# A change to a kernel

A Trainium2 kernel in raw Bass. Each change is traced through the code before it is run; then its result is given, and at the end why.

## The inputs

From the reference program:

~~~python
D_MODEL = 1024
BATCH = 1
SEQ = 256
DEPTH = 1
HEAD_DIM = 64
DIL_GROUPS = ((128, 1), (512, 4), (2048, 16))
N_DIL_GROUPS = 3
A_HEADS_PER_GROUP = 4
A_HEADS = N_DIL_GROUPS * A_HEADS_PER_GROUP
A_WIDTH = A_HEADS * HEAD_DIM
A_OUT = A_HEADS_PER_GROUP * HEAD_DIM
SB_HEADS = 8
SB_WIDTH = SB_HEADS * HEAD_DIM
BLOCK = 128
ROPE_THETA = 10000.0
MEM_LEN = 256
X_HEADS = 4
X_HEAD_DIM = 128
X_WIDTH = X_HEADS * X_HEAD_DIM
D_FF = ((8 * D_MODEL // 3 + 127) // 128) * 128
CONV_WIDTH = 3
EPS = 1e-6
IN_COLS = 3 * A_WIDTH + 3 * SB_WIDTH + 2 * D_MODEL
DEPTH_2 = 2
CHUNK = 64
D_POOL = D_MODEL // 4
POOL_WINDOWS = (2, 4, 8, 16)
N_POOL_GROUPS = len(POOL_WINDOWS)
POOL_GROUP = D_POOL // N_POOL_GROUPS
D_GMLP = 3 * D_MODEL // 8
GMLP_HEADS = 4
GMLP_HEAD_DIM = D_GMLP // GMLP_HEADS
GMLP_BLOCK = 128
D_CONV = D_MODEL - D_POOL - D_GMLP
CONV_WIDTH_2 = 31
D_MIX = D_POOL + D_GMLP + D_CONV
D_IN = D_POOL + 2 * D_GMLP + 2 * D_CONV
D_FF_2 = 2816
N_EXPERTS = 8
TOP_K = 2
def setup_inputs(seed=0):
    out = dict(first_inputs(seed))
    for name, value in second_inputs(seed + 1).items():
        if name != "x":
            out[name + "_2"] = value
    return out
def setup_inputs(seed=0):
    import zlib
    import numpy as np
    out = dict(_drawn_inputs(seed))
    spreads = {}
    factors = {'b_gate': 8.0,
     'ln_x_g': 4.219,
     'ln_mem_g': 7.967,
     'ln_ffn_g': 6.452,
     'conv_b': 8.0,
     'gm_norm_g_2': 3.542,
     'conv_ln_b_2': 3.648,
     'conv_pw_b_2': 2.989}
    for name, (base, spread) in spreads.items():
        noise = np.random.default_rng([zlib.crc32(name.encode()), seed]).standard_normal(out[name].shape)
        drawn = base * np.exp(spread * noise) if base else spread * noise
        out[name] = __import__('jax').numpy.asarray(drawn.astype(out[name].dtype))
    for name, factor in factors.items():
        out[name] = (out[name] * factor).astype(out[name].dtype)
    return out
~~~

## The kernel

This version passes the check below. Parts that the changes do not touch are left out, as marked.

~~~python
from contextlib import ExitStack
import numpy as np
import concourse.bass as bass
from concourse import mybir
F = mybir.dt.float32
FR = mybir.dt.float32r
I32 = mybir.dt.int32
ALU = mybir.AluOpType
ACT = mybir.ActivationFunctionType
AX = mybir.AxisListType.X
CAP = 128
NEG = -1.0e30
# ... lines 13 to 60 left out
        for to in range(256):
# ... lines 62 to 85 left out
    def op(self, fn, *waits, inc=True):
        self.wait(*waits)
        if inc:
            self.n += 1
            self.items.append(lambda e: fn(e).then_inc(self.sem, 1))
        else:
            self.items.append(fn)
        return (self.sem, self.n)
# ... lines 94 to 111 left out
class Banks:
    def __init__(self, banks):
        self.aps, self.free, self.order, self.at = banks, [[] for _ in banks], list(range(len(banks))), 0
    def use(self, order):
        self.order, self.at = list(order), 0
# ... lines 117 to 120 left out
def program(nc, x, mem, consts, w, out, cap):
    ctx = ExitStack()
    with ctx:
        def sem(name):
            return ctx.enter_context(nc.semaphore(name))
        def at(name, shape, off, dt=F):
            n = int(np.prod(shape[1:])) * 4
            assert off + n <= nc.sbuf_usable_end, (name, off, n)
            return nc.alloc_sbuf_tensor_at(name, shape, dt, offset=off)
        arena = nc.sbuf_bytes_remaining() if callable(nc.sbuf_bytes_remaining) else nc.sbuf_bytes_remaining
        base = nc.sbuf_usable_end - arena
        base += -base % 32
        KB = 1024
        splitH = [at(f"splitH{i}", [128, 2048], base + 16 * KB * i, FR) for i in range(3)]
        splitL = [at(f"splitL{i}", [128, 2048], base + 16 * KB * i + 8 * KB, FR) for i in range(3)]
        b0 = base + 48 * KB
        raw = [at(f"raw{i}", [128, 2048], b0 + 8 * KB * i) for i in range(5)]
        splitH.append(at("splitH3", [128, 2048], b0 + 24 * KB, FR))
# ... lines 139 to 146 stand in the diff
        cb = at("cb", [128, 256], b0)
        prm = at("prm", [128, 512], b0 + KB)
        sm = at("sm", [128, 256], b0 + 3 * KB)
        ph = b0 + 4 * KB
        ident, ones = cb[:, 0:128], cb[:, 128:256]
        banks = [ctx.enter_context(nc.psum_tensor(f"bank{i}", [128, 512], F)) for i in range(8)]
        ps = Banks(banks)
        pe, act, dve, pool, sp = (Queue(sem(n)) for n in ("s_pe", "s_act", "s_dve", "s_pool", "s_sp"))
        engines = [pe, act, dve, pool]
        def fence():
            toks = [q.now() for q in engines]
            for q in engines:
                q.wait(*[t for t in toks if t[1]])
            return [t for t in toks if t[1]]
# ... lines 161 to 246 left out
        class Weights:
            def __init__(self, between):
# ... lines 249 to 254 left out
                self.ready = {}
# ... lines 256 to 296 left out
            def split_half(self, q):
# ... lines 298 to 300 left out
                a = act.op(lambda e: e.activation(h[:, o], r[:, o], ACT.Copy), landed)
                d = dve.op(lambda e: e.tensor_tensor(l[:, o], r[:, o], h[:, o].bitcast(F), ALU.subtract), a, landed)
                self.halves[q] = [a, d]
                if q == 1:
                    self.user[0] = 0
                    self.ready[0] = self.halves[0] + self.halves[1]
                    self.slots[s] = (r, self.slots[s][1], self.ready[0])
# ... lines 308 to 312 left out
            def begin_split(self):
# ... lines 314 to 324 left out
                a = act.op(lambda e: e.activation(h[:, 0:size], r[:, 0:size], ACT.Copy), self.landed[n], over)
                def residual():
# ... lines 327 to 329 left out
                    self.ready[n] = [a, d]
# ... lines 331 to 338 left out
            def take(self, key, depth=None):
# ... lines 340 to 349 left out
                return v[0], v[1], self.ready[n], n
# ... lines 351 to 362 left out
            return e.matmul(o, ll, rh, start=False, stop=stop)
        def chunks_of(product, kcs, by, ready, *waits):
            if by is None or not pe.news([by[b] for _, b in kcs]):
                def f(e):
                    for q, (a, b) in enumerate(kcs):
                        last = product(e, q, a, b)
                    return last
                return pe.op(f, ready, *waits)
            for q, (a, b) in enumerate(kcs):
                t = pe.op(lambda e, q=q, a=a, b=b: product(e, q, a, b), ready, by[b], *waits)
            return t
        def wstat(W_, o, nH, nL, m, kcs, start, stop, *waits, by=None):
            H, L, ready, _ = W_
            def product(e, q, a, b):
# ... lines 377 to 382 stand in the diff
                return mm3(e, o, nH[:, b, tb * 128:(tb + 1) * 128], nL[:, b, tb * 128:(tb + 1) * 128],
                           H[:, a, cols[0]:cols[1]], L[:, a, cols[0]:cols[1]],
                           start and q == 0, stop and q == len(kcs) - 1)
            return chunks_of(product, kcs, by, ready, *waits)
        def k8(t):
            return t[:, :].rearrange("p (c n) -> p c n", c=8)
        nAH, nAL, nBH, nBL = k8(RAH), k8(RAL), k8(RBH), k8(RBL)
        def split_from_psum(h, l, src, *waits, scale=None):
            a = act.op(lambda e: e.activation(h, src, ACT.Copy) if scale is None else
                       e.activation(h, src, ACT.Identity, scale=scale), *waits)
            if scale is None:
                d = dve.op(lambda e: e.tensor_tensor(l, src, h.bitcast(F), ALU.subtract), a, *waits)
            else:
                d = dve.op(lambda e: e.scalar_tensor_tensor(l, src, scale, h.bitcast(F), ALU.mult,
# ... lines 397 to 405 left out
        def newton(cols, t):
# ... lines 407 to 412 left out
            for _ in range(3):
# ... lines 414 to 440 left out
        def unit_rows(src, scr, r, tr):
            got = {}
            for q, c0, c1 in ((dve, 0, 256), (act, 640, 1024), (dve, 256, 640)):
                ts = []
                for tb in range(2):
# ... lines 446 to 448 left out
                    else:
                        ts.append(act.op(lambda e, tb=tb, c0=c0, c1=c1: e.activation(
                            scr[:, tb, c0:c1], src[:, tb, c0:c1], ACT.Copy, scale=r[:, tb:tb + 1]), tr[tb]))
# ... lines 452 to 454 left out
        def norm_cols(scr, ts, gname, g0, H, L, *waits, ks=range(8)):
            got = []
            for k in ks:
                b = ps.take()
                def f(e, b=b, k=k):
                    for tb in range(2):
                        last = e.transpose(banks[b][:, tb * 128:tb * 128 + 128],
                                           scr[:, tb, k * 128:(k + 1) * 128], ident)
                    return last
                t = pe.op(f, ts[k], ps.free[b])
                g = split_from_psum(H[:, k, :], L[:, k, :], banks[b][:, 0:256], t, *waits,
# ... lines 466 to 469 left out
        def norm_T(src, scr, gname, g0, H, L, slot, *waits):
            ts = norm_rows(src, scr, slot, *waits)
            got = norm_cols(scr, ts, gname, g0, H, L, *waits)
# ... lines 473 to 482 left out
        def param_loads(which, row, eng):
            loads = []
            for name, k in which:
# ... lines 486 to 498 left out
        def cload(t, first, last, eng=None):
# ... lines 500 to 528 left out
        def over_columns(R, D, td, *waits):
            b = ps.take()
            def f(e):
                for tb in range(2):
                    last = e.matmul(banks[b][:, 128 * tb:128 * tb + 128], ones, D[:, tb, :], start=True, stop=True)
                return last
            t = pe.op(f, td, lc, ps.free[b])
            tR = act.op(lambda e: e.activation(R[:, :], banks[b][:, 0:256], ACT.Copy), t, *waits)
# ... lines 537 to 540 left out
            def f(e):
                for tb in range(2):
                    last = e.transpose(banks[b][:, tb * 128:tb * 128 + 128], src[:, tb, k * 128:(k + 1) * 128], ident)
                return last
            return b, pe.op(f, ps.free[b], lc, *waits)
        def split_rows(bt, gname, H, L, k):
            b, t = bt
            g = split_from_psum(H[:, k, :], L[:, k, :], banks[b][:, 0:256], t, tprm, scale=pcol(gname, k))
# ... lines 549 to 561 left out
        tprm.append(act.op(lambda e, b=b: e.activation(prm[:, 0:16], banks[b][:, 0:16], ACT.Copy), t))
        ps.free[b] = list(tprm)
        turned += [turn_rows(X, k, lx) for k in range(2, 7)]
        nx = [split_rows(turned[k], "ln_mix_g", nAH, nAL, k) for k in range(4)]
        turned.append(turn_rows(X, 7, lx))
        W.split_half(0)
        nx += [split_rows(turned[k], "ln_mix_g", nAH, nAL, k) for k in range(4, 8)]
# ... lines 569 to 573 left out
        def other_params():
            b = ps.take()
            def f(e):
                for i in range(4):
                    last = e.transpose(banks[b][:, i * 128:(i + 1) * 128], stage[:, i, :], ident)
                return last
            t = pe.op(f, rest, ps.free[b])
            tp = act.op(lambda e: e.activation(prm[:, 16:512], banks[b][:, 16:512], ACT.Copy), t)
# ... lines 582 to 592 left out
        yTH = at("yTH", [128, 6, 256], ph + 60 * KB, FR)
        yTL = at("yTL", [128, 6, 256], ph + 66 * KB, FR)
        all8 = [(k, k) for k in range(8)]
        def evac(dst, src, *waits, eng=act):
            if eng is act:
                return act.op(lambda e: e.activation(dst, src, ACT.Copy), *waits)
# ... lines 599 to 615 left out
        Wt = W.take("qk", 1)
# ... lines 617 to 619 left out
        for ks in (all8[:4], all8[4:]):
            pair_t = [wstat(first, banks[pair[m]][:, 0:256], nAH, nAL, m, ks, ks[0][0] == 0, ks[0][0] == 4,
                            ps.free[pair[m]], by=parts) for m in range(2)]
# ... lines 623 to 635 left out
        for unit in range(2, 12):
# ... lines 637 to 639 left out
            t = wstat(Wt, banks[b][:, 0:256], nAH, nAL, unit % 2, all8, True, True, ps.free[b], by=nx)
# ... lines 641 to 668 left out
        def put(dstf, toks, r, tr):
            def g(tb, src, t):
                toks.append(act.op(lambda e: e.activation(dstf(tb), src, ACT.Copy, scale=r[:, tb:tb + 1]), t, tr[tb]))
# ... lines 672 to 674 left out
        for s, _ in enumerate(v_proj("va", 512, put(lambda tb: vA[:, tb, 0:512], va_t, rx, trx), nAH, nAL, nx)):
# ... lines 676 to 685 left out
        Wt = W.take("va2")
        for tb in range(2):
            b = ps.take()
            t = tstat(Wt, banks[b][:, 0:256], nAH, nAL, tb, all8, (0, 256), True, True, ps.free[b])
            va_t.append(act.op(lambda e, b=b, tb=tb: e.activation(
                vA[:, tb, 512:768], banks[b][:, 0:256], ACT.Copy, scale=rx[:, tb:tb + 1]), t, trx[tb]))
# ... lines 692 to 697 left out
        def fill_b():
            for s in range(4):
                Wt = W.take("qkb")
                for m in range(2):
                    u = 2 * s + m
                    b = ps.take()
                    t = wstat(Wt, banks[b][:, 0:256], nAH, nAL, m, all8, True, True, ps.free[b])
# ... lines 705 to 710 left out
            yield from v_proj("vb", 512, put(lambda tb: vB[:, tb, :], vb_t, rx, trx), nAH, nAL, nx)
# ... lines 712 to 726 left out
        def attn_a():
# ... lines 728 to 730 left out
            for i in range(len(its) + 2):
                if i < len(its):
                    j, tb = its[i]
                    W_ = 128 * (tb + 1)
# ... lines 735 to 739 left out
                    def f(e, W_=W_, heads=heads, place=place, tb=tb):
                        for g, h in heads:
                            b, c = place(g)
                            p0 = (h % 2) * 64
                            last = e.matmul(banks[b][:, c:c + W_], qA[p0:p0 + 64, h // 2, tb * 128:tb * 128 + 128],
                                            kA[p0:p0 + 64, h // 2, 0:W_], start=True, stop=True)
                        return last
                    need = [qk_ready[h // 2] for _, h in heads] + [qk_ready[6 + h // 2] for _, h in heads]
# ... lines 748 to 764 left out
                    n = 3 * W_
# ... lines 766 to 770 left out
                if 1 <= i <= len(its):
# ... lines 772 to 776 left out
                    def f(e, S=S, nblk=nblk, bk=bk):
                        for x_ in range(nblk):
                            last = e.transpose(banks[bk[x_ // 4]][:, (x_ % 4) * 128:(x_ % 4) * 128 + 128],
                                               S[:, x_ * 128:(x_ + 1) * 128], ident)
                        return last
                    t = pe.op(f, st[q], [ps.free[b] for b in bk])
                    free[q % 2] = [t]
                    ev = []
                    for y_, b in enumerate(bk):
                        n = min(4, nblk - 4 * y_) * 128
                        ev.append(evac(Pt[:, 512 * y_:512 * y_ + n], banks[b][:, 0:n], t, st.get(("v", q - 2))))
                        ps.free[b] = [ev[-1]]
                    st[("t", q)] = ev
# ... lines 790 to 794 left out
                    def f(e, Pt=Pt, j=j, tb=tb, b=b):
                        blocks = [(g, sb) for g in range(3) for sb in range(tb + 1)]
                        for x_, (g, sb) in enumerate(blocks):
                            h = 4 * g + j
                            last = e.matmul(banks[b][(j % 2) * 64:(j % 2) * 64 + 64, tb * 128:tb * 128 + 128],
                                            vA[:, sb, h * 64:(h + 1) * 64], Pt[:, x_ * 128:(x_ + 1) * 128],
                                            start=(x_ == 0), stop=(x_ == len(blocks) - 1))
                        return last
# ... lines 803 to 811 left out
        def weave(main, filler, n=1):
            at_ = 0
            for _ in main:
# ... lines 815 to 818 left out
            for _ in filler:
# ... lines 820 to 833 left out
                        def f(e, b=b, p0=p0, i=i):
                            e.matmul(banks[b][:, 0:256], kB[p0:p0 + 64, i, 0:128], qB[p0:p0 + 64, i, :],
                                     start=True, stop=True)
                            return e.matmul(banks[b][:, 256:384], kB[p0:p0 + 64, i, 128:256],
                                            qB[p0:p0 + 64, i, 128:256], start=True, stop=True)
# ... lines 839 to 855 left out
                        def f(e, b=b, l=l, n=n):
                            e.matmul(banks[b][:, 0:384], suf, l[:, n:n + 384], start=True, stop=False)
                            return e.matmul(banks[b][:, 128:256], ones, l[:, n + 256:n + 384], start=False,
                                            stop=True)
# ... lines 860 to 871 left out
                    def f(e, aT=aT, b=b, q=q):
                        for p0, n, h in ((0, 0, 2 * q), (64, 384, 2 * q + 1)):
                            e.matmul(banks[b][p0:p0 + 64, 0:256], vB[:, 0, h * 64:(h + 1) * 64],
                                     aT[:, n:n + 256], start=True, stop=False)
                            last = e.matmul(banks[b][p0:p0 + 64, 128:256], vB[:, 1, h * 64:(h + 1) * 64],
                                            aT[:, n + 256:n + 384], start=False, stop=True)
                        return last
# ... lines 879 to 891 left out
        def fill_gates():
            for s in range(4):
                for q, key in enumerate(("ga", "gb")):
                    Wt = W.take(key, 2)
                    for m in range(2):
                        u = 2 * s + m
                        b = ps.take()
                        t = wstat(Wt, banks[b][:, 0:256], nAH, nAL, m, all8, True, True, ps.free[b])
# ... lines 900 to 917 left out
        Wt = W.take("bra")
# ... lines 919 to 925 left out
        for s in range(4):
# ... lines 927 to 948 left out
            ta = act.op(lambda e, h=h, v=v: e.activation(h, v, ACT.Copy), tm_, mixf)
# ... lines 950 to 954 left out
        def down(Wt, nH, nL, kcs, start, stop, *waits, by=None, acc=(0, 1, 2, 3)):
            got = []
            for i, b in enumerate(acc):
                half = i % 2
                got.append(tstat(Wt, banks[b][:, :], nH, nL, i // 2, kcs, (512 * half, 512 * half + 512),
                                 start, stop, ps.free[b] if start else None, *waits, by=by))
# ... lines 961 to 993 left out
        class Lazy:
            def __init__(self, gcol, H, L, rows, home, table):
                self.gcol, self.H, self.L, self.rows, self.table = gcol, H, L, rows, table
# ... lines 997 to 1003 left out
                def f(e):
                    for tb in range(2):
                        last = e.transpose(banks[b][:, tb * 128:tb * 128 + 128],
                                           X[:, tb, k * 128:(k + 1) * 128], ident)
                    return last
                self.tp = pe.op(f, self.tx[0][k // 4], self.tx[1][k // 4], ps.free[b])
                return self.tp
            def split(self, k, b, t):
                self.n[k] = split_from_psum(self.H[:, k, :], self.L[:, k, :], banks[b][:, 0:256], t,
                                            scale=self.gcol(k))
                ps.free[b] = self.n[k]
            def last_slab(self, Wt, nH, nL, kcs, *waits, by=None, acc=(0, 1, 2, 3), spare=(4, 5, 6, 7)):
                self.tx = ([None, None], [None, None])
                self.acc, self.spare = acc, spare
                def bank(i):
                    h = i % 2
                    return tstat(Wt, banks[acc[i]][:, :], nH, nL, i // 2, kcs, (512 * h, 512 * h + 512),
                                 False, True, *waits, by=by)
# ... lines 1022 to 1053 left out
            def first_pair(self, Wt, bk):
                nH, nL = self.H, self.L
                for m in range(2):
                    wstat(Wt, banks[bk[m]][:, 0:256], nH, nL, m, all8[:4], True, False, ps.free[bk[m]], by=self.n)
                self.later()
                tt = [wstat(Wt, banks[bk[m]][:, 0:256], nH, nL, m, all8[4:], False, True, by=self.n)
                      for m in range(2)]
                W.release(Wt[3], tt[1])
                return tt
            def spread(self):
                R, D, td = self.R, self.D, self.td
                b = ps.take()
                def f(e):
                    for tb in range(2):
                        last = e.matmul(banks[b][:, 128 * tb:128 * tb + 128], ones, D[:, tb, :],
                                        start=True, stop=True)
                    return last
                t = pe.op(f, td, ps.free[b])
                self.tR = act.op(lambda e: e.activation(R[:, :], banks[b][:, 0:256], ACT.Copy), t)
                ps.free[b] = [self.tR]
            def second_pair(self, Wt, bk, between=()):
                tt = [wstat(Wt, banks[bk[0]][:, 0:256], self.H, self.L, 0, all8, True, True, ps.free[bk[0]], by=self.n)]
                self.spread()
                parts = max(len(between), 1)
                for p in range(parts):
# ... lines 1079 to 1081 left out
                    t = wstat(Wt, banks[bk[1]][:, 0:256], self.H, self.L, 1, ks, p == 0, p == parts - 1,
                              ps.free[bk[1]] if p == 0 else None, by=self.n)
                tt.append(t)
                W.release(Wt[3], tt[1])
                return tt
            def scaled(self, dst, src, *waits):
                return dve.op(lambda e: e.tensor_tensor(dst, src, self.R[:, :], ALU.mult), self.tR, *waits)
# ... lines 1089 to 1091 left out
        lz = Lazy(gain("ln_x_g", 0), nAH, nAL, Rows(0), ph + 50 * KB, ACT.Exp)
        for s in range(4):
            Wt = W.take("wo", 2 if s == 3 else 3)
            kcs = [(0, 2 * s), (1, 2 * s + 1)]
            if s < 3:
                t = down(Wt, mixH, mixL, kcs, s == 0, False, by=n1, acc=acc_wo)
                W.release(Wt[3], t[3])
            else:
                lz.last_slab(Wt, mixH, mixL, kcs, by=n1, acc=acc_wo, spare=(0, 1, 2, 3))
        ps.use([4, 5, 6, 7, 0, 1, 2, 3])
        q_t = {}
        tt = []
        bk = [ps.take() for _ in range(4)]
        tt += lz.first_pair(W.take("xq", 1), bk[0:2])
        tt += lz.second_pair(W.take("xq", 1), bk[2:4])
        for u in range(4):
            q_t[u] = lz.scaled(qB[:, u, :], banks[bk[u]][:, 0:256], tt[u])
# ... lines 1109 to 1117 left out
                def f(e, b=b, i=i):
                    for tb in range(2):
                        last = e.matmul(banks[b][:, 256 * tb:256 * tb + 256], qB[:, i, tb * 128:tb * 128 + 128],
                                        kX[:, i, :], start=True, stop=True)
                    return last
# ... lines 1123 to 1142 left out
                def f(e, b=b, q=q):
                    for mb in range(2):
                        for tb in range(2):
                            last = e.transpose(banks[b][:, 256 * mb + 128 * tb:256 * mb + 128 * tb + 128],
                                               SC[q % 2][:, 256 * tb + 128 * mb:256 * tb + 128 * mb + 128], ident)
                    return last
# ... lines 1149 to 1155 left out
                def f(e, b=b, q=q):
                    for mb in range(2):
                        last = e.matmul(banks[b][:, 0:256], vX[:, mb, q * 128:(q + 1) * 128],
                                        PT[q % 2][:, 256 * mb:256 * mb + 256], start=(mb == 0), stop=(mb == 1))
                    return last
# ... lines 1161 to 1166 left out
        for s in range(2):
            Wt = W.take("xo", 3 - s)
            kcs = [(0, 2 * s), (1, 2 * s + 1)]
            if s < 1:
                t = down(Wt, yTH, yTL, kcs, True, False, by=o_t)
                W.release(Wt[3], t[3])
            else:
                uH = at("uH", [128, 8, 256], ph + 12 * KB, FR)
                uL = at("uL", [128, 8, 256], ph + 46 * KB, FR)
                lz = Lazy(gain("ln_ffn_g", 0), uH, uL, Rows(0), ph + 43 * KB, ACT.Silu)
                lz.last_slab(Wt, yTH, yTL, kcs, by=o_t)
# ... lines 1178 to 1194 left out
        py = at("py", [128, 2, 256], ph + 59 * KB)
# ... lines 1196 to 1198 left out
        rtH = at("rtH", [128, 8, 8], ph + 72 * KB + 256, FR)
        rtL = at("rtL", [128, 8, 8], ph + 72 * KB + 512, FR)
# ... lines 1201 to 1220 left out
        def ffn(lz, conv, nxt, loads):
            hfree = {i: None for i in range(4)}
            gfree = {0: None, 1: None}
            hT = {}
            t = None
            nn = []
            ps.use([0, 2, 1, 3, 4])
            def opening(early, G, V, Y, ev):
# ... lines 1229 to 1232 left out
                def scale(q):
                    bk, tt = early[q]
                    for m in range(2):
                        rows[q, m] = lz.scaled(up[q][m][:, :], banks[bk[m]][:, 0:256], tt[m])
# ... lines 1237 to 1260 left out
                ev[1] = dve.op(lambda e: e.tensor_tensor(Y[:, :, :], G[:, :, :], V[:, :, :], ALU.mult),
                               end[1, 0], end[1, 1], tg)
                return rest
            for i in range(12):
# ... lines 1265 to 1268 left out
                if i < 11:
                    G, V, Y = fb[i % 2], fb[2 + i % 2], fb[4 + i % 2]
                    ev = {}
                    early = []
                    if i == 0:
                        bk = [ps.take() for _ in range(4)]
                        early.append((bk[0:2], lz.first_pair(W.take("ug", 1), bk[0:2])))
                        Wt = W.take("uv", 1)
                        if conv:
                            ps.use([4, 5, 6, 7])
                            ts = unit_rows(X, scr, lz.r, lz.tr)
                            def columns(ks):
                                nn.extend(norm_cols(scr, ts, "ln_ffn_g", 0, nAH, nAL, ks=ks)[0])
                            early.append((bk[2:4], lz.second_pair(Wt, bk[2:4], (
                                lambda: columns(range(4)), lambda: columns(range(4, 8))))))
                            rest_of_split = opening(early, G, V, Y, ev)
                        else:
                            early.append((bk[2:4], lz.second_pair(Wt, bk[2:4])))
                            nn.extend(lz.n)
                    for which, key in enumerate(("ug", "uv")):
                        if i == 0:
                            bk, tt = early[which]
                        else:
# ... lines 1292 to 1305 stand in the diff
                                else:
                                    tq = dve.op(lambda e, G=G, Y=Y, m=m, src=src: e.tensor_tensor(Y[:, m, :], G[:, m, :], src, ALU.mult),
                                                tq, ev[0], gfree[i % 2])
                                ev[which].append(tq)
                            if i > 0 and (which == 0 or i < 10):
                                W.ahead(2 if i < 10 else 3)
                            continue
                        if i == 0:
                            continue
                        D = (G, V)[which]
                        last = []
                        for m in range(2):
                            ch = 22 * which + 2 * i + m
                            src, tq = banks[bk[m]][:, 0:256], tt[m]
                            wc = [prm[:, CW + 44 * k + ch:CW + 44 * k + ch + 1] for k in range(3)]
                            ta = act.op(lambda e, D=D, m=m, src=src, wc=wc, ch=ch: e.activation(
                                D[:, m, :], src, ACT.Identity, bias=pcol("conv_b", ch), scale=wc[2]),
                                tq, gfree[i % 2])
# ... lines 1324 to 1328 left out
                        if which == 0:
                            rest = W.begin_split() if i == 1 else None
                            ev[0] = act.op(lambda e, G=G: e.activation(G[:, :, :], G[:, :, :], ACT.Silu), last)
                            if rest:
                                rest()
                        else:
                            ev[1] = dve.op(lambda e, G=G, V=V, Y=Y: e.tensor_tensor(
                                Y[:, :, :], G[:, :, :], V[:, :, :], ALU.mult), last, ev[0], gfree[i % 2])
                        if which == 0 or i < 10:
# ... lines 1338 to 1341 left out
                    ta = act.op(lambda e, h=h, yf=yf: e.activation(h, yf, ACT.Copy), ev[1], hfree[i % 4])
                    tl = dve.op(lambda e, h=h, l=l, yf=yf: e.tensor_tensor(l, yf, h.bitcast(F), ALU.subtract), ta)
                    gfree[i % 2] = [ta, tl]
                    if conv and i == 0:
# ... lines 1346 to 1361 left out
        class BothRows(Rows):
# ... lines 1363 to 1387 left out
            def residual(self):
                t = newton([[stat(q, 0, tb) for q in (0, 5, 6)] for tb in range(2)], self.t1)
                return lambda: [act.op(lambda e, tb=tb: e.activation(X[:, tb, :], xg[:, tb, :], ACT.Copy,
# ... lines 1391 to 1397 left out
        nxt = Lazy(lambda k: gg[:, k:k + 1], nAH, nAL, both, ph + 70 * KB, ACT.Sigmoid)
        tx = ffn(lz, True, nxt, first_loads)
        lz, ll, lcn = nxt, got["layer"], got["band"]
        def mixers(l, lz, ll, tx, nxt):
# ... lines 1402 to 1427 left out
            def some_taps(n):
                for _ in range(n):
                    next(dve_taps, None)
            def glu(u, bk, tt):
                t = lz.scaled(sgc[:, u, :], banks[bk[1]][:, 0:256], tt[1])
                ps.free[bk[1]] = [t]
                t = act.op(lambda e: e.activation(sgc[:, u, :], sgc[:, u, :], ACT.Sigmoid), t)
                t = lz.scaled(sgc[:, u, :], sgc[:, u, :], t)
                th[u] = dve.op(lambda e: e.tensor_tensor(hc[:, u, 32:288], banks[bk[0]][:, 0:256], sgc[:, u, :],
                                                         ALU.mult), tt[0], t, hz)
                ps.free[bk[0]] = [th[u]]
            bk = [ps.take() for _ in range(4)]
            tt = lz.first_pair(W.take("mc", 1), bk[0:2])
            tt += lz.second_pair(W.take("mc", 1), bk[2:4])
            ps.use([4, 5, 6, 7, 0, 2, 1, 3])
            glu(1, bk[0:2], tt[0:2])
            W.ahead(1)
            some_taps(3)
            glu(2, bk[2:4], tt[2:4])
# ... lines 1447 to 1449 left out
            tt = [wstat(Wt, banks[bk[m]][:, 0:256], nAH, nAL, m, all8, True, True, ps.free[bk[m]], by=ndy)
                  for m in range(2)]
            W.release(Wt[3], tt[1])
            some_taps(6)
            glu(0, bk, tt)
            if l == 0:
                scale_residual = lz.rows.residual()
            def put_r(dstf, toks, *waits):
                def g(tb, src, t):
                    toks.append(act.op(lambda e: e.activation(dstf(tb), src, ACT.Copy, scale=lz.r[:, tb:tb + 1]),
# ... lines 1460 to 1463 left out
            for _ in v_proj("mv", 384, put_r(lambda tb: vn[:, tb, :], tv), nAH, nAL, ndy):
# ... lines 1465 to 1470 left out
            for _ in v_proj("mu", 384, put_r(lambda tb: uu[:, tb, :], tu), nAH, nAL, ndy):
                some_taps(5)
            b = ps.take()
            def f(e, b=b):
                for h in range(4):
                    last = e.transpose(banks[b][:, h * 128:(h + 1) * 128], wsr[:, h, :], ident)
                return last
# ... lines 1478 to 1487 left out
            for tb in range(2):
                b = ps.take()
                t = tstat(Wt, banks[b][:, 0:256], nAH, nAL, tb, all8, (0, 256), True, True, ps.free[b])
# ... lines 1491 to 1501 left out
                def f(e, b=b, m=m):
                    for q in range(2):
                        o, g = banks[b][64 * q:64 * q + 64, :], 2 * m + q
                        e.matmul(o[:, 0:256], at_rows[:, 0, 64 * g:64 * g + 64], band[:, g, 0:256],
                                 start=True, stop=False)
                        last = e.matmul(o[:, 128:256], at_rows[:, 1, 64 * g:64 * g + 64], band[:, g, 256:384],
                                        start=False, stop=True)
                    return last
# ... lines 1510 to 1515 left out
                def f(e, b=b, tb=tb):
                    for h in range(4):
                        last = e.matmul(banks[b][:, 96 * h:96 * h + 96], wsT[:, h, :],
                                        vn[:, tb, 96 * h:96 * h + 96], start=True, stop=True)
                    return last
# ... lines 1521 to 1529 left out
            def f(e, b=b):
                for k in range(31):
                    last = e.matmul(banks[b][:, 0:256], diag[:, k, :], hc[:, 0, 2 + k:258 + k],
                                    start=(k == 0), stop=(k == 30))
                return last
# ... lines 1535 to 1542 left out
                def f(e, b=b, m=m):
                    for q in range(2):
                        last = e.matmul(banks[b][64 * q:64 * q + 64, 0:256], plw[64 * q:64 * q + 64, m, :],
                                        py[64 * q:64 * q + 64, m, :], start=True, stop=True)
                    return last
# ... lines 1548 to 1553 left out
                def f(e, b=b, u=u):
                    for tb in range(2):
                        last = e.transpose(banks[b][:, 128 * tb:128 * tb + 128],
                                           yg[:, tb, 128 * u:128 * u + 128], ident)
                    return last
# ... lines 1559 to 1565 left out
                def f(e):
                    for u in range(3):
                        last = e.matmul(banks[b][:, 0:256], ones, src[:, u, :], start=(u == 0), stop=(u == 2))
                    return last
                return b, pe.op(f, ps.free[b], *waits)
            Wt = W.take("mo", 0)
            down(Wt, catH, catL, [(0, 0), (1, 1)], True, False, by=cat)
# ... lines 1573 to 1575 left out
            def down_half(tb, kcs):
                for i in (2 * tb, 2 * tb + 1):
                    tstat(Wt, banks[i][:, :], catH, catL, tb, kcs, (512 * (i % 2), 512 * (i % 2) + 512), False, False,
                          by=cat)
# ... lines 1580 to 1590 left out
            def f(e, b=b):
                for tb in range(2):
                    for u in range(3):
                        last = e.matmul(banks[b][:, 2 * tb:2 * tb + 2], sq[:, u, 128 * tb:128 * tb + 128],
                                        ones[:, 0:2], start=(u == 0), stop=(u == 2))
                return last
            t = pe.op(f, td, ps.free[b])
            down(Wt, catH, catL, [(1, 3)], False, False, by=cat)
# ... lines 1599 to 1608 left out
            def f(e, b=b):
                for tb in range(2):
                    last = e.matmul(banks[b][:, 128 * tb:128 * tb + 128], ones, rs[:, tb, 0:128],
                                    start=True, stop=True)
                return last
# ... lines 1614 to 1616 left out
            down(Wt, catH, catL, [(0, 4)], False, False, by=cat)
# ... lines 1618 to 1629 left out
                def f(e, b=b, u=u):
                    for k in range(3):
                        last = e.matmul(banks[b][:, 0:256], pww[:, k, 128 * u:128 * u + 128], sq[:, k, :],
                                        start=(k == 0), stop=(k == 2))
                    return last
# ... lines 1635 to 1645 left out
            down(Wt, catH, catL, [(1, 5)], False, False, by=cat)
            W.release(Wt[3], pe.now())
            Wt = W.take("mo", 2)
            nxt.last_slab(Wt, catH, catL, [(0, 6), (1, 7)], by=cat)
# ... lines 1650 to 1655 left out
        nxt = Lazy(gain("norm2_g_2", 0), nAH, nAL, Rows(0), ph + 43 * KB, ACT.Silu)
        mixers(0, lz, ll, tx, nxt)
        lz, tx = nxt, nxt.tx
# ... lines 1659 to 1663 left out
        nxt = Lazy(gain("norm1_g_2", 8), nAH, nAL, Rows(0), ph + 70 * KB, ACT.Sigmoid)
        tx = ffn(lz, False, nxt, second_loads)
        lz, ll, lg, lr, lc2 = nxt, got["layer"], got["grow"], got["rt"], got["c2"]
        t_rtH = act.op(lambda e: e.activation(rtH[:, :, :], rt[:, :, :], ACT.Copy), lr)
# ... lines 1668 to 1671 left out
        lz = nxt
# ... lines 1673 to 1676 left out
        Pm = at("Pm", [128, 2, 256], ph + 18 * KB, FR)
        Pt = [at(f"Pt{i}", [128, 512], ph + (13, 20)[i] * KB, FR) for i in range(2)]
        hTH = [at(f"hTH{i}", [128, 512], ph + 22 * KB + 4 * KB * i, FR) for i in range(2)]
        hTL = [at(f"hTL{i}", [128, 512], ph + 24 * KB + 4 * KB * i, FR) for i in range(2)]
        yH = at("yH", [128, 1024], ph + 30 * KB, FR)
        yL = at("yL", [128, 1024], ph + 34 * KB, FR)
        sg = [at(f"sg{i}", [128, 512], ph + 38 * KB + 4 * KB * i) for i in range(2)]
        hh = [at(f"hh{i}", [128, 512], ph + 40 * KB + 4 * KB * i) for i in range(2)]
        iota, before, tie, eidx = c2[:, 0:128], c2[:, 128:256], c2[:, 256:320], c2[:, 320:328]
# ... lines 1686 to 1692 left out
            def f(e, b=b, half=half):
                for k in range(4 * half, 4 * half + 4):
                    last = mm3(e, banks[b][0:8, 0:256], rtH[:, k, :], rtL[:, k, :], nBH[:, k, :], nBL[:, k, :],
                               k == 0, k == 7)
                return last
# ... lines 1698 to 1700 left out
        t = act.op(lambda e, b=b: e.activation(lgT[0:8, :], banks[b][0:8, 0:256], ACT.Copy), t)
        ps.free[b] = [t]
# ... lines 1703 to 1706 left out
        def f(e, b=b):
            for tb in range(2):
                last = e.transpose(banks[b][:, 8 * tb:8 * tb + 8], lgT[0:8, 128 * tb:128 * tb + 128],
                                   ident[0:8, 0:8])
            return last
        t = pe.op(f, t, ps.free[b])
        lgf = row_load(grow[:, :], w["final_g_2"], 1024, txg)
        tokH = RAH[:, :].rearrange("p (b d) -> p b d", b=2)
        tokL = RAL[:, :].rearrange("p (b d) -> p b d", b=2)
        L = rr[:, 0:16].rearrange("p (t e) -> p t e", t=2)
# ... lines 1717 to 1725 left out
        ps.free[b] = [t]
        lj = L.unsqueeze(2).broadcast_to([128, 2, 8, 8])
        le = L.unsqueeze(3).broadcast_to([128, 2, 8, 8])
# ... lines 1729 to 1737 left out
        lz.r, lz.tr = lz.rows.finish(tn)
        trh = [[act.op(lambda e, o=o, tb=tb: e.activation(tokH[:, tb, o], scr[:, tb, o], ACT.Copy,
# ... lines 1740 to 1742 left out
        def f(e):
            e.matmul(banks[b][:, 0:8], before, sel[:, 0, :], start=True, stop=True)
            e.matmul(banks[b][:, 8:16], before, sel[:, 1, :], start=True, stop=False)
            return e.matmul(banks[b][:, 8:16], ones, sel[:, 0, :], start=False, stop=True)
        tp = pe.op(f, tsel, lc2, ps.free[b])
        bn = 0
        def f(e):
            e.matmul(banks[bn][:, 0:8], ones, sel[:, 0, :], start=True, stop=False)
            return e.matmul(banks[bn][:, 0:8], ones, sel[:, 1, :], start=False, stop=True)
        tn = pe.op(f, tsel, ps.free[bn])
        ps.free[bn] = [tn]
        t = dve.op(lambda e: e.scalar_tensor_tensor(rr[:, 48:64], banks[b][:, 0:16], 1000.0, rr[:, 32:48],
                                                    ALU.add, ALU.mult), tp)
        ps.free[b] = [t]
# ... lines 1757 to 1763 left out
        def behind_first_gather():
            W.grow([at("rawx_scr", [128, 2048], ph)], [trh, lrow])
            t = [dve.op(lambda e, tb=tb: e.tensor_scalar(L[:, tb, :], L[:, tb, :], lz.r[:, tb:tb + 1], None,
                                                         ALU.mult), tl, lz.tr[tb]) for tb in range(2)]
            tm1 = dve.op(lambda e: e.tensor_reduce(m1, L, AX, ALU.max, negate=True), t)
            t = [act.op(lambda e, tb=tb: e.activation(gate[:, tb, :], L[:, tb, :], ACT.Exp,
# ... lines 1770 to 1780 left out
        xgH = [RBH[:, 0:1024], RBH[:, 1024:2048], at("xgH2", [128, 1024], ph + 62 * KB, FR)[:, :]]
        xgL = [RBL[:, 0:1024], RBL[:, 1024:2048], at("xgL2", [128, 1024], ph + 66 * KB, FR)[:, :]]
        xgH, xgL = ([v.rearrange("p (c s) -> p c s", c=8) for v in q] for q in (xgH, xgL))
        misc = Banks(banks)
        misc.free = ps.free
        def experts(jobs, posof, gateof, ready0, gates0, between=None):
# ... lines 1787 to 1789 left out
            gfree = {}
# ... lines 1791 to 1794 left out
            def turn_picks(p):
                b = misc.take()
                def f(e):
                    for j in pairs[p]:
                        for tb in range(2):
                            o = 256 * (j % 2) + 128 * tb
                            last = e.transpose(banks[b][:, o:o + 128],
                                               Pm[:, tb, 128 * (j % 2):128 * (j % 2) + 128].bitcast(F), ident)
                    return last
# ... lines 1804 to 1806 left out
                ps.free[b] = [act.op(lambda e: e.activation(Pt[p % 2][:, 0:n], banks[b][:, 0:n], ACT.Copy), t, busy)]
                for j in pairs[p]:
                    st["pt", j] = ps.free[b]
            def collect(p, n, low, *waits):
                b = misc.take()
                src, dst = (tokL, xgL) if low else (tokH, xgH)
                w_ = 128 * len(pairs[p])
                def f(e):
                    for c in range(2):
                        for tb in range(2):
                            d = 128 * (2 * n + c)
                            last = e.matmul(banks[b][:, 256 * c:256 * c + w_], src[:, tb, d:d + 128], Pm[:, tb, 0:w_],
                                            start=(tb == 0), stop=(tb == 1))
                    return last
                t = pe.op(f, st["p", p], ps.free[b], *waits)
                st["gathered", p] = t
                def evict():
                    got = []
                    for j in pairs[p]:
# ... lines 1826 to 1828 left out
                        if low:
                            g = dve.op(lambda e, o=o, sv=sv: e.tensor_copy(o, sv), *wt)
                        else:
                            g = act.op(lambda e, o=o, sv=sv: e.activation(o, sv, ACT.Copy), *wt)
# ... lines 1833 to 1848 left out
                def f(e, b=b, half=half):
                    e.matmul(banks[b][:, :], placed(j, tb), yH[:, 512 * half:512 * half + 512], start=True, stop=False)
                    return e.matmul(banks[b][:, :], placed(j, tb), yL[:, 512 * half:512 * half + 512], start=False,
                                    stop=True)
# ... lines 1853 to 1861 left out
                        def f(e, bb=bb, o=o, y=y, start=start):
                            for tb in range(2):
                                last = e.matmul(banks[bb[tb]][:, :], placed(j, tb), y[:, o], start=start, stop=not start)
                            return last
# ... lines 1866 to 1870 left out
            def turn(q):
                b = misc.take()
                def f(e, b=b, q=q):
                    for k in range(4):
                        last = e.transpose(banks[b][:, 128 * k:128 * k + 128],
                                           hh[q % 2][:, 128 * k:128 * k + 128], ident)
                    return last
                t = pe.op(f, st[("h", q)], ps.free[b])
                gfree[("h", q % 2)] = [t]
                st[("ht", q)] = split_from_psum(hTH[q % 2][:, :], hTL[q % 2][:, :], banks[b][:, :], t,
                                                gfree.get(("t", q % 2)))
# ... lines 1882 to 1889 left out
            for n in range(4):
                high = collect(0, n, False, hrow[n // 2])
                low = collect(0, n, True, lrow_[n // 2])
# ... lines 1893 to 1898 left out
            for c in range(len(chunks) + 1):
                held = []
                if c < len(chunks):
                    j, i = chunks[c]
                    bk = {}
                    for which, key in enumerate(("moe_wg_2", "moe_wu_2")):
                        b = ps.take()
                        for s in range(2):
                            H, Lw, rdy, n = W.take(key)
                            def f(e, b=b, s=s, H=H, Lw=Lw, j=j):
                                for k in range(4):
                                    kk = 4 * s + k
                                    last = mm3(e, banks[b][:, :], xgH[j % 3][:, kk, :], xgL[j % 3][:, kk, :],
                                               H[:, k, :], Lw[:, k, :], s == 0 and k == 0, s == 1 and k == 3)
                                return last
# ... lines 1914 to 1943 left out
                if c > 0:
# ... lines 1945 to 1947 left out
                    for s in range(2):
                        H, Lw, rdy, n = W.take("moe_wd_2")
# ... lines 1950 to 1953 left out
                        def f(e, some, s=s, H=H, Lw=Lw, q=q, i=i):
                            for k, half in some:
                                kk = 2 * s + k
                                last = mm3(e, banks[half][:, :], hTH[q % 2][:, 128 * kk:128 * kk + 128],
                                           hTL[q % 2][:, 128 * kk:128 * kk + 128],
                                           H[:, k, 512 * half:512 * half + 512],
                                           Lw[:, k, 512 * half:512 * half + 512],
                                           i == 0 and s == 0 and k == 0, i == 6 and s == 1 and k == 1)
                            return last
# ... lines 1963 to 2073 left out
            def f(e):
                with e.If(overflow[q] > 0):
                    for item in inner:
                        item(e)
                with e.Else():
                    if n1 > n0:
                        e.wait_ge(q.sem, n0)
                        e.sem_inc(q.sem, n1 - n0)
                    for count, inc in dmas.items():
                        if count.n > inc:
                            e.wait_ge(count.sem, count.n - inc)
                        e.sem_inc(count.sem, inc)
# ... lines 2086 to 2096 left out
        def _(e):
# ... lines 2098 to 2100 left out
        def _(e):
# ... lines 2102 to 2104 left out
        def _(e):
# ... lines 2106 to 2108 left out
        def _(e):
# ... lines 2110 to 2112 left out
        def _(e):
# ... lines 2114 to 2134 left out
~~~

## The check

Each version is built for the chip and then run in the instruction-level simulator with its race detector on. The run must end, and the outputs must be finite and agree with the reference within bounds. A version can fail by a data race, a semaphore race, a deadlock, NaN or inf, wrong values, a read of memory that it has not written, or a refusal by the build. The simulator fills memory that was never written with NaN and refuses most reads of bytes that still belong to an earlier tile. The race detector takes semaphore waits and drains, with what follows from them, as order. Queue order serves between TensorE's matmuls and transposes, except in the row-tile case below; on another engine it does not order a compute instruction's write after an earlier compute instruction's read, whatever the distance. It also counts as data races, when nothing orders them, two engines on one PSUM bank and 32-partition quadrant, reads included; two matmuls from different row tiles of one tiling mode into one bank and quadrant; and two Pool instructions in which different Q7 cores both read or both write the same 16 partitions, the cores being counted from each operand's start partition. A wait on an engine's compute instruction covers its earlier compute instructions. Most reads of SBUF or PSUM bytes last written under another tensor's name are refused, padding included.

## Change 1, to the kernel above

~~~diff
--- before.py
+++ after.py
@@ -139,8 +139,8 @@
         splitL.append(at("splitL3", [128, 2048], b0 + 32 * KB, FR))
         b0 += 40 * KB
         X = at("X", [128, 2, 1024], b0)
-        RAH = at("RAH", [128, 2048], b0 + 8 * KB, FR)
-        RAL = at("RAL", [128, 2048], b0 + 16 * KB, FR)
+        RA = at("RA", [128, 2, 2048], b0 + 8 * KB, FR)
+        RAH, RAL = RA[:, 0, :], RA[:, 1, :]
         RBH = at("RBH", [128, 2048], b0 + 24 * KB, FR)
         RBL = at("RBL", [128, 2048], b0 + 32 * KB, FR)
         b0 += 40 * KB
@@ -377,6 +377,19 @@
                 return mm3(e, o, H[:, a, m * 128:(m + 1) * 128], L[:, a, m * 128:(m + 1) * 128],
                            nH[:, b, :], nL[:, b, :], start and q == 0, stop and q == len(kcs) - 1)
             return chunks_of(product, kcs, by, ready, *waits)
+        def wstat_wide(W_, b, m, *waits):
+            H, L, ready, _ = W_
+            o = banks[b][:, :].rearrange("p (q t) -> p q t", q=2)
+            def f(e):
+                for k in range(8):
+                    h, l = H[:, k, m * 128:(m + 1) * 128], L[:, k, m * 128:(m + 1) * 128]
+                    if k:
+                        e.matmul(o[:, 0, :], l, nAH[:, k, :], start=False, stop=False)
+                    last = e.matmul(o, h, RA[:, :, 256 * k:256 * k + 256], start=k == 0, stop=k == 7)
+                    if k == 0:
+                        last = e.matmul(o[:, 0, :], l, nAH[:, k, :], start=False, stop=False)
+                return last
+            return pe.op(f, ready, *waits)
         def tstat(W_, o, nH, nL, tb, kcs, cols, start, stop, *waits, by=None):
             H, L, ready, _ = W_
             def product(e, q, a, b):
@@ -1292,14 +1305,23 @@
                             Wt = W.take(key, 2 if i < 10 else (3, 1)[which])
                             bk = [ps.take(), ps.take()]
                             tt = [wstat(Wt, banks[bk[m]][:, 0:256], nAH, nAL, m, all8, True, True,
-                                        ps.free[bk[m]], by=nn) for m in range(2)]
+                                        ps.free[bk[m]], by=nn) if conv else
+                                  wstat_wide(Wt, bk[m], m, ps.free[bk[m]], nn) for m in range(2)]
                             W.release(Wt[3], tt[1])
                         if not conv:
                             ev[which] = []
                             for m in range(2):
                                 src = up[which][m][:, :]
-                                tq = lz.scaled(src, banks[bk[m]][:, 0:256], tt[m], ev[0] if which else gfree[i % 2])
-                                ps.free[bk[m]] = [tq]
+                                if i == 0:
+                                    tq = lz.scaled(src, banks[bk[m]][:, 0:256], tt[m], ev[0] if which else None)
+                                    ps.free[bk[m]] = [tq]
+                                else:
+                                    low = act.op(lambda e, src=src, b=bk[m]: e.activation(
+                                        src, banks[b][:, 256:512], ACT.Copy), tt[m], gfree[(i + 1) % 2])
+                                    tq = dve.op(lambda e, src=src, b=bk[m]: e.tensor_tensor(
+                                        src, src, banks[b][:, 0:256], ALU.add), low, gfree[i % 2])
+                                    ps.free[bk[m]] = [low, tq]
+                                    tq = lz.scaled(src, src, tq)
                                 if which == 0:
                                     tq = act.op(lambda e, G=G, m=m, src=src: e.activation(G[:, m, :], src, ACT.Silu),
                                                 tq, gfree[i % 2])
~~~

### Trace

1. The hunks in order.
 - Allocation: `RAH` and `RAL`, two [128, 2048] fp32r tensors at b0+8 KiB and b0+16 KiB, become one `RA` [128, 2, 2048] at b0+8 KiB, with two slices carrying the old names.
 - New `wstat_wide`: one PSUM bank viewed as two halves of 256 columns, with a moving operand taken from `RA`.
 - `ffn`, i > 0 and `conv` false: `wstat_wide` replaces `wstat`, and `nn` becomes a plain wait.
 - `ffn`, evacuation: i == 0 keeps the old scaling with `None` in place of `gfree[i % 2]`. For i > 0 an ACT copy of columns 256:512, a DVE add of columns 0:256 and an SBUF scaling write `up[which][m]`. `ps.free` holds the copy and the add.

2. Layout of `RA`. `at` computes 2*2048*4 = 16384 bytes, from b0+8 KiB to b0+24 KiB, where `RBH` starts. Row 0 covers the former RAH bytes and row 1 the former RAL bytes, so there is no growth. `k8(RAH)` does `t[:, :].rearrange("p (c n) -> p c n", c=8)`. The slice is [128, 2048] with unit step, so 8 chunks of 256 come out as before. `tokH = RAH[:, :].rearrange("p (b d) -> p b d", b=2)` also stays valid. Other printed accesses go through nAH, nAL, tokH and tokL. Both halves now carry the name RA for writers and readers alike.

3. Does the wide moving operand hold the right data? For k=0, `RA[:, :, 0:256]` is nAH[:, 0, :] followed by nAL[:, 0, :]. For k=3 it is columns 768:1024 of each row, and for k=7 columns 1792:2048. In the `conv=False` call, `lz` was built as `Lazy(gain("norm2_g_2", 0), nAH, nAL, ...)`, so its splits wrote these bytes. The dtype is FR, the same as the stationary H and L. Partitions come from dim 0 and the later steps are 2048 and 1 elements inside the tensor's own row. The moving size is 512 columns and the output is 512 fp32, exactly one bank, within the limit in the Trainium skill's PSUM page.

4. Accumulation bits, the first trip. k=0: `e.matmul(o, h, ..., start=True)` clears the bank's bits and writes all 512 columns, H·nH on the left and H·nL on the right. Then `o[:, 0, :]` takes L·nH with start=False, and its bits are set, so it adds. k=1 to 6: L·nH adds on the left, then the wide matmul adds on both sides. k=7: L·nH comes first, and the wide matmul carries stop=True over the whole bank. Per k the terms are H·nH, H·nL and L·nH, which are the three of the split product; the left and right halves must be summed afterwards. `last` is the k=7 wide matmul, so the increment rides on the final instruction. PE matmuls complete in program order and all use full rows, so no row-tile conflict arises.

5. Does `nn` as a wait cover every chunk? At i=0, `nn.extend(lz.n)` runs after `first_pair` and `second_pair`, whose `by=self.n` already needed all eight. Each entry is a list of an ACT and a DVE token. Is a nested list accepted by `wait`, whose body is left out? The printed `pe.op(f, st[q], [ps.free[b] for b in bk])` already hands over a list of token lists. Both the high and low halves are therefore waited for.

6. The bank. Both halves are written after `ps.free[bk[m]]`. For i=1 the banks come from `ps.take`, and each carries the tokens of its last readers. The ACT copy waits `tt[m]`. The DVE add waits `low`, so ACT and DVE never read the bank together. `lz.scaled(src, src, tq)` no longer touches PSUM, so `ps.free = [low, tq]`, assigned before `tq` is rebound, names both readers. The next PE write to the bank waits for both. Assigning first also keeps the later token out, which is harmless. The other m uses another bank. The accumulators of the down product are chosen in left-out lines; the pool order that supplies `bk` is not changed.

7. Reuse of `up[0][m]`, i=1. The new writer is ACT. Earlier accesses at i=0: the DVE scaling wrote it and the ACT Silu read it. ACT queue order does not protect the write after the read. The copy waits `gfree[(i + 1) % 2]` = gfree[0], set at i=0 as `[ta, tl]`. `ta` is an ACT instruction issued after those Silu ops, and a wait on it covers them. At i=5 the index is 0, holding i=4's tokens; at i=10 it is 1, holding i=9's. The previous trip is always the one named.

8. Reuse of `up[1][m]`. Its last reader in trip i-1 is the DVE multiply into Y, recorded in `ev[1]`. `ta` waits `ev[1]`, and the copy waits `ta`. That closes write after read across engines, and the DVE writer before it as well. The old code also waited `ev[0]` when `which` was 1, and the copy drops that. Would this matter? Only if up[1] shared bytes with up[0], since the Silu reads up[0] in the same trip. The allocation of `up` is left out. `opening` indexes `up[q][m]` and records `rows[q, m]` for four separate results, which points to four buffers. In the old code `ev[0]` had a use with distinct buffers too: through the Silu's wait on DVE it ordered the DVE rewrite behind DVE's own earlier read. No printed line shows an overlap.

9. The in-place chain. The add reads `src` after `low`. `scaled` reads `src` after the add's `tq`, and also waits `self.tR` for R. The Silu waits the scaled `tq`; for `which` 1 the multiply into Y waits the scaled `tq`, `ev[0]` and `gfree[i % 2]`. Add and scaling each write exactly the elements they read, with no shifted overlap. The DVE add has one PSUM and one SBUF input, both fp32. The ACT copy reads fp32 PSUM into fp32 SBUF. All are legal.

10. Values: (H·nH + L·nH) + H·nL, then times R, matches the old three-term sum apart from fp32 rounding order. At i=0 only columns 0:256 are used, filled by the ordinary `wstat` of `first_pair`/`second_pair`, and the i == 0 branch reads only these. Replacing `gfree[0]` by `None` there changes nothing, as `gfree = {0: None, 1: None}`.

11. Can the added ACT wait form a cycle? `low` waits `tt[m]`, issued earlier, and tokens of trip i-1. `tl` waits only on `ta` and earlier work. Every token exists before the instruction that waits on it, and no wait reaches forward. The lambdas bind `src` and `b` as defaults; `f` builds h and l inside its own k loop. The weight slot is released by `tt[1]`, whose f includes the last read of H and L, and m=0's completion precedes it on PE.

12. Weighing. No fault was found. The riskiest new access is the ACT write of `up[which][m]` over data read in the previous trip; `tt[m], gfree[(i + 1) % 2]` closes it through `ta`. What remains is the unseen placement of `up` and the builder's acceptance of the two-part output view. The forecast is a pass.

Verdict before the run: it passes the check (chance of passing: 86 in 100).

### Result

The version passed the check.

## Why change 1 passed

A near version read memory that it had not written, or went out of bounds:

~~~text
RuntimeError: Attempt to read data for sbuf tensor RA_65 (id: 22) accessed memory that's potentially conflicting with
  - RAH_63 (line 129, 
~~~

From that version to this one:

~~~diff
--- before.py
+++ after.py
@@ -140,7 +140,6 @@
         b0 += 40 * KB
         X = at("X", [128, 2, 1024], b0)
-        RAH = at("RAH", [128, 2048], b0 + 8 * KB, FR)
-        RAL = at("RAL", [128, 2048], b0 + 16 * KB, FR)
         RA = at("RA", [128, 2, 2048], b0 + 8 * KB, FR)
+        RAH, RAL = RA[:, 0, :], RA[:, 1, :]
         RBH = at("RBH", [128, 2048], b0 + 24 * KB, FR)
         RBL = at("RBL", [128, 2048], b0 + 32 * KB, FR)
~~~

The change passes because the wide matmul reads one tensor that its producers also write. `wstat_wide` streams `RA[:, :, 256 * k:256 * k + 256]`, which is nAH and nAL of one chunk side by side. The line that keeps this right is `RAH, RAL = RA[:, 0, :], RA[:, 1, :]`. `nAH` and `nAL` are built by `k8` from those slices, so the splits in `Lazy` write under the name RA, and the matmul reads under it.

The near version kept two tensors `RAH` and `RAL` and laid `RA` over the same bytes. The splits wrote under the old names. The message says a read "for sbuf tensor RA_65" is "potentially conflicting with" "RAH_63". The reader is likely the wide matmul, the only printed read of `RA` there; the message does not name it. The deciding rule is the check's own: most reads of bytes last written under another tensor's name are refused, and this one was. The addresses were the same in both versions.

The other exposed place is the new ACT write of `up[which][m]`. It waits `gfree[(i + 1) % 2]`, the previous trip's `[ta, tl]`. `ta` follows the Silu on ACT and waits `ev[1]`, the multiply, so both old readers are done. The DVE add waits `low`, so the two engines do not read one bank together.

On a chip. No chip run of this version is shown, and a pass in the simulator leaves that open.

The trace in hindsight. Step 2 decided it: "Both halves now carry the name RA for writers and readers alike" is exactly what the near version lacked. Step 12 ranked the ACT rewrite of `up` as riskiest instead; step 7 and step 8 close that with the right tokens, recounted: at i=5 index 0 holds trip 4, at i=10 index 1 holds trip 9.

Step 5 rested on the left-out body of `wait`, step 8 on the left-out allocation of `up`, and step 6 on left-out accumulator lines. The result settles these for this kernel in the simulator, and also the builder's acceptance of the two-part output view, left open in step 12.

To carry over. When a change reads two neighbouring SBUF buffers through one wider access pattern, check that the writers' names are slices of that same tensor and not separate tensors at the same addresses. When an evacuation's first write moves to another engine, check that its waits cover the previous trip's readers.
